# A change to a kernel

A Trainium2 kernel in Tile for eight cores. Each change is traced through the code before it is run; then its result is given, and at the end why.

## The reference

~~~python
import jax
import jax.numpy as jnp
from jax import lax
import numpy as np
D_MODEL = 1024
BATCH = 1
SEQ = 512
DEPTH = 2
CHUNK = 64
N_META = 16
N_HEADS_A = 8
HEAD_DIM = 64
D_A = N_HEADS_A * HEAD_DIM
N_IDX_HEADS = 8
IDX_DIM = HEAD_DIM
TOPK_MAX = 256
POOL_WINDOWS = (2, 4, 8, 16)
N_POOL_GROUPS = len(POOL_WINDOWS)
D_B = D_MODEL // 2
POOL_GROUP_DIM = D_B // N_POOL_GROUPS
Q_BLOCK = 128
ROPE_THETA = 10000.0
EPS = 1e-6
NEG_INF = -1e30
IN_WIDTHS = (D_A, HEAD_DIM, HEAD_DIM, D_A, D_B, D_B, N_IDX_HEADS * IDX_DIM, IDX_DIM, N_IDX_HEADS, 2 * D_MODEL)
D_IN = sum(IN_WIDTHS)
kernel_name = 'hybrid_dsa_pool_gated_block'
def rms_norm(x, g):
    xf = x.astype(jnp.float32)
    y = xf * lax.rsqrt(jnp.mean(xf * xf, axis=-1, keepdims=True) + EPS)
    return (y * g.astype(jnp.float32)).astype(x.dtype)
def rope_tables(length, dim):
    inv_freq = 1.0 / (ROPE_THETA ** (jnp.arange(0, dim, 2, dtype=jnp.float32) / dim))
    ang = jnp.arange(length, dtype=jnp.float32)[:, None] * inv_freq[None, :]
    ang = jnp.concatenate([ang, ang], axis=-1)
    return jnp.cos(ang), jnp.sin(ang)
def apply_rope(x, cos, sin):
    half = x.shape[-1] // 2
    xf = x.astype(jnp.float32)
    rot = jnp.concatenate([-xf[..., half:], xf[..., :half]], axis=-1)
    return (xf * cos + rot * sin).astype(x.dtype)
def chunk_id(pos):
    return jnp.where(pos < N_META, 0, 1 + (pos - N_META) // CHUNK)
def indexer_sparse_attention(q, k, v, q_idx, k_idx, w_idx, k_top):
    B, T = q.shape[0], q.shape[1]
    n_blk = -(-T // Q_BLOCK)
    t_pad = n_blk * Q_BLOCK
    def to_blocks(a):
        a = jnp.pad(a, [(0, 0), (0, t_pad - T)] + [(0, 0)] * (a.ndim - 2))
        return jnp.moveaxis(a.reshape((B, n_blk, Q_BLOCK) + a.shape[2:]), 1, 0)
    key_chunk = chunk_id(jnp.arange(T))
    query_chunk = chunk_id(jnp.arange(t_pad)).reshape(n_blk, Q_BLOCK)
    k_idx_f = k_idx.astype(jnp.float32)
    idx_scale = (N_IDX_HEADS ** -0.5) * (IDX_DIM ** -0.5)
    attn_scale = HEAD_DIM ** -0.5
    gather = jax.vmap(lambda table, ids: table[ids])
    def one_block(args):
        qb, qib, wib, qcb = args
        s = jnp.einsum('bqhd,bkd->bqhk', qib.astype(jnp.float32), k_idx_f)
        score = jnp.einsum('bqhk,bqh->bqk', jax.nn.relu(s), wib.astype(jnp.float32) * idx_scale)
        visible = key_chunk[None, :] <= qcb[:, None]
        score = jnp.where(visible[None], score, NEG_INF)
        _, sel = lax.top_k(score, k_top)
        valid = key_chunk[sel] <= qcb[None, :, None]
        kg = gather(k, sel)
        vg = gather(v, sel)
        logits = jnp.einsum('bqhd,bqkd->bqhk', qb, kg).astype(jnp.float32) * attn_scale
        logits = jnp.where(valid[:, :, None, :], logits, NEG_INF)
        p = jax.nn.softmax(logits, axis=-1).astype(vg.dtype)
        return jnp.einsum('bqhk,bqkd->bqhd', p, vg)
    out = lax.map(one_block, (to_blocks(q), to_blocks(q_idx), to_blocks(w_idx), query_chunk))
    return jnp.moveaxis(out, 0, 1).reshape(B, t_pad, N_HEADS_A, HEAD_DIM)[:, :T]
def multiscale_pool(u, pool_w, pool_b, pool_s):
    B, T, C = u.shape
    G = POOL_GROUP_DIM
    uf = u.astype(jnp.float32)
    cs = jnp.concatenate([jnp.zeros((B, 1, C), jnp.float32), jnp.cumsum(uf, axis=1)], axis=1)
    t1 = jnp.arange(1, T + 1, dtype=jnp.float32)
    means = []
    for g, w in enumerate(POOL_WINDOWS):
        csg = cs[..., g * G:(g + 1) * G]
        lag = jnp.concatenate([jnp.zeros((B, w, G), jnp.float32), csg[:, :T + 1 - w]], axis=1)
        cnt = jnp.minimum(t1, float(w))
        means.append((csg[:, 1:] - lag[:, 1:]) / cnt[None, :, None])
    pooled = (jnp.concatenate(means, axis=-1) - uf).astype(u.dtype).reshape(B, T, N_POOL_GROUPS, G)
    mixed = jnp.einsum('btgc,gcd->btgd', pooled, pool_w) + pool_b.reshape(N_POOL_GROUPS, G)
    return mixed.reshape(B, T, C) * pool_s
def hybrid_layer(x, norm_g, w_in, qn_g, kn_g, pool_w, pool_b, pool_s, w_a, w_b, w_out, cos, sin, k_top):
    B, T, _ = x.shape
    h = rms_norm(x, norm_g)
    proj = jnp.einsum('btd,de->bte', h, w_in)
    q, k, v, gate_a, u_b, gate_b, q_idx, k_idx, w_idx, merge = jnp.split(
        proj, np.cumsum(IN_WIDTHS)[:-1].tolist(), axis=-1)
    cos_h, sin_h = cos[:, None, :], sin[:, None, :]
    q = apply_rope(rms_norm(q.reshape(B, T, N_HEADS_A, HEAD_DIM), qn_g), cos_h, sin_h)
    k = apply_rope(rms_norm(k, kn_g), cos, sin)
    q_idx = apply_rope(q_idx.reshape(B, T, N_IDX_HEADS, IDX_DIM), cos_h, sin_h)
    k_idx = apply_rope(k_idx, cos, sin)
    attn = indexer_sparse_attention(q, k, v, q_idx, k_idx, w_idx, k_top).reshape(B, T, D_A)
    y_a = jnp.einsum('bte,ed->btd', attn * jax.nn.silu(gate_a), w_a)
    pooled = multiscale_pool(u_b, pool_w, pool_b, pool_s)
    y_b = jnp.einsum('bte,ed->btd', pooled * jax.nn.silu(gate_b), w_b)
    g_a, g_b = jnp.split(jax.nn.sigmoid(merge), 2, axis=-1)
    return x + jnp.einsum('btd,de->bte', g_a * y_a + g_b * y_b, w_out)
def setup_float32(seed: int = 0) -> dict:
    key = jax.random.key(0)
    ks = jax.random.split(key, 12)
    def nrm(k, shape, scale):
        return scale * jax.random.normal(k, shape, jnp.float32)
    return {
        'x': nrm(ks[0], (BATCH, SEQ, D_MODEL), 1.0),
        'meta_tokens': nrm(ks[1], (N_META, D_MODEL), 1.0),
        'norm_gain': 1.0 + nrm(ks[2], (DEPTH, D_MODEL), 0.05),
        'w_in': nrm(ks[3], (DEPTH, D_MODEL, D_IN), D_MODEL ** -0.5),
        'q_norm_gain': 1.0 + nrm(ks[4], (DEPTH, HEAD_DIM), 0.05),
        'k_norm_gain': 1.0 + nrm(ks[5], (DEPTH, HEAD_DIM), 0.05),
        'pool_w': nrm(ks[6], (DEPTH, N_POOL_GROUPS, POOL_GROUP_DIM, POOL_GROUP_DIM), POOL_GROUP_DIM ** -0.5),
        'pool_b': nrm(ks[7], (DEPTH, D_B), 0.02),
        'pool_scale': 1.0 + nrm(ks[8], (DEPTH, D_B), 0.1),
        'w_branch_a': nrm(ks[9], (DEPTH, D_A, D_MODEL), D_A ** -0.5),
        'w_branch_b': nrm(ks[10], (DEPTH, D_B, D_MODEL), D_B ** -0.5),
        'w_out': nrm(ks[11], (DEPTH, D_MODEL, D_MODEL), D_MODEL ** -0.5),
    }
def reference_float32(x, meta_tokens, norm_gain, w_in, q_norm_gain, k_norm_gain, pool_w, pool_b, pool_scale,
              w_branch_a, w_branch_b, w_out):
    B, S, _ = x.shape
    k_top = min(TOPK_MAX, S // 4)
    meta = jnp.broadcast_to(meta_tokens.astype(x.dtype)[None], (B, N_META, D_MODEL))
    h = jnp.concatenate([meta, x], axis=1)
    T = S + N_META
    cos, sin = rope_tables(T, HEAD_DIM)
    for l in range(DEPTH):
        h = hybrid_layer(h, norm_gain[l], w_in[l], q_norm_gain[l], k_norm_gain[l], pool_w[l], pool_b[l],
                         pool_scale[l], w_branch_a[l], w_branch_b[l], w_out[l], cos, sin, k_top)
    return h[:, N_META:]
_drawn_inputs = setup_float32
def setup_float32(seed=0):
    import zlib
    import numpy as np
    out = dict(_drawn_inputs(seed))
    spreads = {}
    factors = {'q_norm_gain': 8.0, 'k_norm_gain': 8.0, 'pool_b': 6.016}
    for name, (base, spread) in spreads.items():
        noise = np.random.default_rng([zlib.crc32(name.encode()), seed]).standard_normal(out[name].shape)
        drawn = base * np.exp(spread * noise) if base else spread * noise
        out[name] = jnp.asarray(drawn.astype(out[name].dtype))
    for name, factor in factors.items():
        out[name] = (out[name] * factor).astype(out[name].dtype)
    return out
def setup_inputs():
    return {k: jnp.asarray(v).astype(jnp.bfloat16) for k, v in setup_float32(0).items()}
def reference(**inputs):
    out = reference_float32(**{k: v.astype(jnp.float32) for k, v in inputs.items()})
    return jax.tree.map(lambda v: v.astype(jnp.bfloat16), out)
~~~

## The kernel

This version passes the check below. Parts that the changes do not touch are left out, as marked.

~~~python
import ml_dtypes
import numpy as np
from concourse import mybir
import concourse.bass as bass
from concourse.dve_ops import TENSOR_TENSOR_REDUCE_ADD_MIN
BF = mybir.dt.bfloat16
F16 = mybir.dt.float16
F32 = mybir.dt.float32
F32R = mybir.dt.float32r
A = mybir.AluOpType
AF = mybir.ActivationFunctionType
GROUPS = [list(range(8))]
NT = 80
# ... lines 14 to 17 left out
def _core_tables():
    inv = (1.0 / (np.float32(10000.0) ** (np.arange(0, 64, 2, dtype=np.float32) / np.float32(64)))).astype(np.float32)
    tab = np.zeros((8, 128, 160 + 264 + 1), np.float32)
    for c in range(8):
        pos = np.concatenate([16 + 64 * c + np.arange(64), np.arange(16)]).astype(np.float32)
        ang = (pos[:, None] * inv[None, :]).astype(np.float32)
        cos, sin = np.cos(ang).astype(np.float32).T, np.sin(ang).astype(np.float32).T
        tab[c, :, 0:80] = np.concatenate([cos, cos, cos, cos], 0)
        tab[c, :, 80:160] = np.concatenate([sin, sin, sin, sin], 0)
        for half in range(2):
            own = (64 * np.arange(8)[:, None] + 32 * half + np.arange(32)[None, :]).reshape(-1)
            order = (1, -1)[half]
            idx = np.concatenate([16 + own, 8 * half + np.arange(8)][::order])
            vis = np.concatenate([own // 64 <= c, np.ones(8, bool)][::order])
            tab[c, 64 * half : 64 * half + 64, 160:424] = np.where(vis, -(idx * 1e-30), -1e30)[None, :]
        tab[c, :, 424] = c >= 4
    return tab.reshape(8 * 128, 425)
def _common_tables():
    ident = np.eye(128, dtype=np.float32)
    q = np.arange(128) % 64
    pair = (q[:, None] == q[None, :]).astype(np.float32)
    rot = np.zeros((128, 128), np.float32)
# ... lines 40 to 43 left out
    rotd = np.zeros((128, 128), np.float32)
    rotd[0:64, 0:64] = rotd[0:64, 64:128] = rot[0:64, 0:64]
    sel_a, sel_b = pair.copy(), pair.copy()
    sel_a[64:], sel_b[:64] = 0.0, 0.0
    swd = np.zeros((128, 128), np.float32)
    swd[0:64] = sel_a[0:64][np.arange(64) ^ 32]
    return np.concatenate([ident, sel_a, rot, rotd, swd, sel_b], 1).astype(ml_dtypes.bfloat16)
def _pool_table():
    inv = np.zeros((4, 16), np.float32)
    for g, w in enumerate((2, 4, 8, 16)):
        inv[g] = w / np.minimum(np.arange(1, 17), w)
    return np.broadcast_to(inv.reshape(1, 64), (128, 64)).astype(np.float32)
def kernel(tc, ins, outs):
    nc = tc.nc
    ctab = nc.inline_tensor(_core_tables(), name="core_tab")
    gtab = nc.inline_tensor(_common_tables(), name="common_tab")
    itab = nc.inline_tensor(_pool_table(), name="pool_tab")
    nc.scalar.preload_act_table_set("natural_log_exp_and_others")
    pid_sp = nc.sync.partition_id()
    pid_g = nc.gpsimd.partition_id()
    with (
        tc.sbuf_pool(name="const", bufs=1) as cst,
# ... lines 66 to 68 left out
        tc.psum_pool(name="pj", bufs=4) as ppj,
        tc.psum_pool(name="lg", bufs=2) as plg,
        tc.manual_schedule(),
    ):
        V, S, P, T = nc.vector, nc.scalar, nc.gpsimd, nc.tensor
        w_in = ins["w_in"]
        def pj(shape, dt=F32):
            return ppj.tile(shape, dt, name="pj", tag="pj")
        def lg(shape):
            return plg.tile(shape, F32, name="lg", tag="lg")
        xr = cst.tile([NT, 1024], BF, name="xr")
        nc.sync.dma_start(out=xr[0:64, :], in_=ins["x"][0])
        gb = cst.tile([128, 768], BF, name="gb")
        S.dma_start(out=gb[:], in_=gtab[:, :])
        nc.sync.dma_start(out=xr[64:80, :], in_=ins["meta_tokens"][:, :])
        sv0 = cst.tile([16, 128], BF, name="sv0")
        S.dma_start(out=sv0[:], in_=ins["norm_gain"].rearrange("l (k p) -> (l k) p", p=128))
        sg4 = cst.tile([4, 64], BF, name="sg4")
        def wsrc(l, a, b):
            return w_in[l].rearrange("(k p) n -> p k n", p=128)[:, :, a if b is None else slice(a, b)]
        W = [dict(), dict()]
        def load_w(l, key, gated=True):
            d = W[l]
            def dma(o, i):
                if gated:
                    P.memset(o[0:1, 0, 0:1], 0.0)
# ... lines 95 to 103 left out
            elif key == "U":
                t = wp.tile([128, 8, 512], BF, name="WU")
                dma(t[:], wsrc(l, 1152, 1664))
            elif key == "G":
                t = wp.tile([128, 8, 384], BF, name="WG")
                dma(t[:, :, 0:128], wsrc(l, bass.ds(pid_sp * 128 + (pid_sp >> 2) * 512 + 640, 128), None))
                dma(t[:, :, 128:384], wsrc(l, bass.ds(pid_sp * 256 + 2760, 256), None))
# ... lines 111 to 113 left out
            elif key == "B":
                t = wp.tile([128, 4, 1024], BF, name="WB")
                dma(t[:], ins["w_branch_b"][l].rearrange("(k p) n -> p k n", p=128))
            elif key == "O":
                t = wp.tile([128, 8, 1024], BF, name="WO")
                for hf in range(2):
                    s = slice(512 * hf, 512 * hf + 512)
# ... lines 121 to 123 left out
        ct = cst.tile([128, 425], F32, name="ct")
        nc.sync.dma_start(out=ct[:], in_=ctab[bass.ds(pid_sp * 128, 128), :])
        load_w(0, "Q", False)
        P.dma_start(out=sg4[0:2, :], in_=ins["q_norm_gain"][:, :])
        P.dma_start(out=sg4[2:4, :], in_=ins["k_norm_gain"][:, :])
        pw = cst.tile([128, 8, 128], BF, name="pw")
        ps2 = cst.tile([128, 2], BF, name="ps2")
        psc = cst.tile([128, 2], F32, name="psc")
        pb4 = cst.tile([4, 2, 128], BF, name="pb4")
        pws = cst.tile([128, 8, 128], F16, name="pws")
        pbs = cst.tile([4, 2, 128], F16, name="pbs")
        ind = cst.tile([4, 4, NT], F16, name="ind")
        invt = cst.tile([128, 64], F32, name="invt")
        onesr = cst.tile([128, 128], F32R, name="onesr")
        V.memset(onesr[:].bitcast(F32), 1.0 / 1024.0)
        blkr = cst.tile([128, 128], F32R, name="blkr")
        V.memset(blkr[:].bitcast(F32), 0.0)
        V.memset(blkr[0:64, 0:64].bitcast(F32), 1.0 / 64.0)
        V.memset(blkr[64:128, 64:128].bitcast(F32), 1.0 / 64.0)
        ones1 = cst.tile([128, 1], F32, name="ones1")
        V.memset(ones1[:], 1.0)
        neg = cst.tile([128, 1], F32, name="neg")
        V.memset(neg[:], -1.0)
        mm = cst.tile([128, 16 * NR - 126], F32, name="mm")
        V.memset(mm[:], -1e29)
        epsc = cst.tile([128, 2], F32, name="epsc")
        V.memset(epsc[:, 0:1], EPS)
        V.memset(epsc[:, 1:2], float(np.log(0.125)))
        zer = cst.tile([128, 512], BF, name="zer")
# ... lines 153 to 156 left out
                T.matmul(t[:], lhsT=zer[:, 0:128], rhs=zer[:], start=True, stop=True)
        pe_busy(7)
        def pe_fill(n):
            t = pj([128, 512])
# ... lines 161 to 168 stand in the diff
        gf = cst.tile([128, 640], F32, name="gf")
        ident, rot = gf[:, 0:128], gf[:, 256:384]
        dup, rotd, swd = gf[0:64, 128:256], gf[0:64, 384:512], gf[0:64, 512:640]
        invc = invt[:].rearrange("p (g t) -> p g t", g=4)
        cosT, sinT, vmask = ct[:, 0:80], ct[:, 80:160], ct[:, 160:424]
        id16 = cst.tile([128, 128], F16, name="id16")
        vec = cst.tile([128, 40], F32, name="vec")
        ps = pj([128, 16], BF)
        T.transpose(ps[:], sv0[:], idb[0:16, 0:16])
        V.tensor_copy(vec[:, 0:16], ps[:])
        xp = []
        for hf in range(2):
            ps = pj([128, 4, NT], BF)
            for k in range(4):
                f = 4 * hf + k
                T.transpose(ps[:, k, :], xr[:, f * 128 : (f + 1) * 128], idb[0:NT, 0:NT])
            xp.append(ps)
        xT = wk2.tile([128, 8, NT], F32, name="xT")
        g4 = cst.tile([64, 4], F32, name="g4")
        def small_vectors(step):
            if step == 1:
                ps = pj([128, 2, 4])
# ... lines 191 to 194 left out
            ps = pj([64, 4], BF)
# ... lines 196 to 198 left out
        def scaled_tables(l):
            cs = cst.tile([128, 4, NT], F32, name=f"cs{l}")
            for i in (1, 0):
                for j, tab in enumerate((cosT, sinT)):
                    col = 32 + 4 * i + 2 * j + l
                    P.tensor_scalar(out=cs[:, 2 * i + j, :], in0=tab, scalar1=vec[:, col : col + 1], scalar2=None, op0=A.mult)
            css.append(cs)
        def bc(ap, n):
# ... lines 207 to 213 stand in the diff
            V.tensor_tensor(out=xg[:, c, :], in0=src, in1=vec[:, 8 * l + c.start : 8 * l + c.stop].unsqueeze(2).broadcast_to([128, c.stop - c.start, NT]), op=A.mult)
        def norm_half(hf, src, l, sq, xg):
            s = halves[hf]
            S.activation(out=sq[:, s, :], in_=src, func=AF.Square)
            norm_gain(xg, src, l, s)
        def norm_tiles():
            sq = wk.tile([128, 8, NT], F32R, name="sq", tag="LS")
            xg = wk.tile([128, 8, NT], F32, name="xg", tag="t25b")
# ... lines 222 to 225 left out
        for l in range(2):
            last = l == 1
            Wl = W[l]
            nt = 64 if last else NT
            ps = pj([128, NT])
# ... lines 231 to 233 left out
            rstd = wk.tile([128, NT], F32, name="rstd")
            S.activation(out=rstd[:], in_=ps[:], func=AF.Ln, bias=epsc[:, 0:1])
            S.activation(out=rstd[:], in_=rstd[:], func=AF.Exp, scale=-0.5)
            if l == 0:
                V.tensor_copy(gf[:], gb[:, 0:640])
                V.tensor_copy(id16[:], idb)
                V.tensor_copy(ind[:], idb[0:4, 0:4].unsqueeze(2).broadcast_to([4, 4, NT]))
            h32 = wk.tile([128, 8, NT], F32, name="h32", tag="t25a")
            hi = wk.tile([128, 8, NT], F16, name="hi")
            lo = wk.tile([128, 8, NT], F16, name="lo")
            for s in halves:
                V.tensor_tensor(out=h32[:, s, :], in0=xg[:, s, :], in1=bc(rstd[:], 4), op=A.mult)
                S.copy(out=hi[:, s, :], in_=h32[:, s, :])
            for s in halves:
                V.tensor_tensor(out=lo[:, s, :], in0=h32[:, s, :], in1=hi[:, s, :], op=A.subtract)
            if l == 0:
                for hf in range(2):
                    S.copy(out=xT[:, halves[hf], :], in_=xp[hf][:])
            hio = wk.tile([128, 8, 64], F16, name="hio")
            P.tensor_copy(hio[:], hi[:, :, 0:64])
            def proj(out, lhs, n=NT, parts=(0, 1)):
# ... lines 255 to 269 left out
            RV = wk.tile([128, 9, 128], F32, name="RV")
            RV16 = RV[:].bitcast(F16)
# ... lines 272 to 277 left out
            with tc.collective(replica_groups=GROUPS, shared_outs=shared, sems=len(shared)) as cc:
# ... lines 279 to 295 left out
                cc.remote_dma_broadcast_einops(KIr, kir[:].rearrange("p j f -> p (j f)"), remote_sem=cc.sems[0], repeat="R p f -> S p R f")
                cc.wait_inc(cc.sems[0], 16, acquire=[KIr])
                cc.remote_dma_broadcast_einops(hall[:].rearrange("p r k f -> p r (k f)"), hio[:].rearrange("p k f -> p (k f)"), remote_sem=cc.sems[1], repeat="R p f -> S p R f")
# ... lines 299 to 368 left out
                def score_mm(h):
# ... lines 370 to 382 left out
                    else:
                        V.tensor_scalar(out=Sc[:], in0=R[:], scalar1=w, scalar2=None, op0=A.mult)
                    acc_s[c] = Sc[:]
                send16 = send[:].bitcast(F16)
                rawk = wk.tile([64, NT], F32, name="rawk")
                vT = wk.tile([64, 16], F16, name="vT")
                for h in range(8):
                    score_mm(h)
                    if last and h in (1, 2):
                        S.copy(out=xs[hp[h - 1], :], in_=xrow[h - 1][:].rearrange("p a b -> p (a b)"))
                    if h == 3:
                        ps0 = pj([64, NT])
# ... lines 395 to 399 left out
                    elif h == 6:
                        S.copy(out=rawk[:], in_=ps0[:])
                        psv = pj([64, NT])
                        proj(psv[:], cols(WQ, 576, 64), parts=rest)
                Sc = wk.tile([128, 264], F32, name="Sc")
                V.tensor_tensor(out=Sc[:], in0=acc_s[0], in1=acc_s[1], op=A.add)
                Sc = Sc[:]
                psq2 = pj([128, 4, NT])
                for p in range(4):
                    proj(psq2[:, p, 0:nt], cols(WQ, 128 * p, 128), n=nt)
                qraw = wk.tile([128, 4, nt], F32, name="qraw")
                S.copy(out=qraw[:], in_=psq2[:, :, 0:nt])
                qsq = wk.tile([128, 4, nt], F32R, name="qsq")
                S.activation(out=qsq[:], in_=psq2[:, :, 0:nt], func=AF.Square)
                psk = pj([128, 2, NT])
                T.matmul(psk[:, 0, :], lhsT=dup, rhs=rawk[:], start=True, stop=True)
                T.matmul(psk[:, 1, :], lhsT=rotd, rhs=rawk[:], start=True, stop=True)
                psr = pj([128, 4, nt])
                T.matmul(psr[:].rearrange("p a b -> p (a b)"), lhsT=rot, rhs=qraw[:].rearrange("p a b -> p (a b)"), start=True, stop=True)
                ksq = wk.tile([128, NT], F32R, name="ksq")
                S.activation(out=ksq[:], in_=psk[:, 0, :], func=AF.Square)
                k2 = wk.tile([128, 4, NT], F32, name="k2")
                S.copy(out=send16[0:64, 128:192], in_=psv[:, 0:64])
                S.copy(out=vT[:], in_=psv[:, 64:80])
                psu = pj([128, 4, NT])
                for p in range(2):
                    proj(psu[:, p, :], cols(WU, 128 * p, 128), parts=rest)
                psb = pj([128, NT])
                T.matmul(psb[:], lhsT=blkr[:], rhs=ksq[:], start=True, stop=True)
                krs = wk.tile([128, NT], F32, name="krs")
                S.activation(out=krs[:], in_=psb[:], func=AF.Ln, bias=epsc[:, 0:1])
                S.activation(out=krs[:], in_=krs[:], func=AF.Exp, scale=-0.5)
                for p in range(2, 4):
# ... lines 433 to 443 stand in the diff
                def gate_tile(t):
                    ps = pj([128, 512])
                    gate_mm(ps, t, 0)
                    gate_mm(ps, t, 1)
                    return ps
                def sigmoid_steps(out, src, tmp):
                    return (
                        lambda: S.activation(out=tmp, in_=src, func=AF.Exp, scale=-1.0),
                        lambda: S.activation(out=tmp, in_=tmp, func=AF.Ln, bias=1.0),
                        lambda: S.activation(out=out, in_=tmp, func=AF.Exp, scale=-1.0),
                    )
                def sigmoid(out, src, tmp):
                    S.activation(out=tmp, in_=src, func=AF.Exp, scale=-1.0)
                    S.activation(out=tmp, in_=tmp, func=AF.Ln, bias=1.0)
                    S.activation(out=out, in_=tmp, func=AF.Exp, scale=-1.0)
                psx = pj([128, 512])
                psn, gmm = psx[:, 0 : 4 * nt].rearrange("p (a b) -> p a b", a=4), psx[:, 320:368].rearrange("p (a b) -> p a b", a=3)
                T.matmul(psn, lhsT=blkr[:], rhs=qsq[:], start=True, stop=True, skip_group_check=True)
                if not last:
                    for t in range(3):
                        for k in range(8):
                            T.matmul(gmm[:, t, :], lhsT=WG[:, k, 128 * t : 128 * t + 128], rhs=hi[:, k, 64:80], start=k == 0, stop=k == 7, skip_group_check=True)
                rq = wk.tile([128, 4, nt], F32, name="rq")
                S.activation(out=rq[:], in_=psn, func=AF.Ln, bias=epsc[:, 0:1])
                S.activation(out=rq[:], in_=rq[:], func=AF.Exp, scale=-0.5, bias=epsc[:, 1:2])
                if not last:
                    P.tensor_scalar(out=psc[:], in0=ps2[:], scalar1=-1.0, scalar2=ct[:, 424:425], op0=A.add, op1=A.mult)
# ... lines 471 to 477 stand in the diff
                hooks = {
                    1: lambda: V.tensor_tensor(out=q1[:, 0], in0=qraw[:], in1=bc(cs[:, 0, 0:nt], 4), op=A.mult),
                    2: lambda: V.tensor_tensor(out=k2[:, 0:2, :], in0=psk[:], in1=cs[:, 2:4, :], op=A.mult),
                    3: lambda: V.tensor_tensor(out=q1[:, 1], in0=psr[:], in1=bc(cs[:, 1, 0:nt], 4), op=A.mult),
# ... lines 482 to 495 left out
                P.tensor_tensor(out=k2[:, 2, :], in0=k2[:, 0, :], in1=k2[:, 1, :], op=A.add)
                P.tensor_tensor(out=k2[:, 3, :], in0=k2[:, 2, :], in1=krs[:], op=A.mult)
                P.tensor_copy(send16[:, 0:64], k2[:, 3, 0:64])
                P.tensor_tensor(out=send16[:, 64:128], in0=k2[:, 3, 0:64], in1=send16[:, 0:64], op=A.subtract)
                cc.remote_dma_broadcast_einops(RV[:, 1:9, :], send[:], remote_sem=cc.sems[2], repeat="R p f -> S p R f")
                cc.wait_inc(cc.sems[2], 16, acquire=[RV[:, 1:9, :]])
                load_w(l, "B")
                load_w(l, "A")
                qs = wk.tile([128, 4, nt], F32, name="qs")
                QH = wk.tile([128, 4, 2, 64], F16, name="QH")
                QHm = wk.tile([128, 4, 2, 16], F16, name="QHm")
# ... lines 507 to 516 stand in the diff
                def split_lo(X, c):
                    P.tensor_tensor(out=X[64:128, :, 1, :], in0=qs[64:128, :, c], in1=X[64:128, :, 0, :], op=A.subtract)
                    P.tensor_tensor(out=X[64:128, :, 0, :], in0=qs[0:64, :, c], in1=X[0:64, :, 0, :], op=A.subtract)
                graw = wk.tile([128, 8, 64], F32, name="graw")
                th0 = wk.tile([128, 8, 64], F32, name="th0")
                th1 = wk.tile([128, 8, 64], F32, name="th1")
                S.activation(out=graw[:].rearrange("p a b -> p (a b)"), in_=gate0[:], func=AF.Copy, scale=psc[:, l : l + 1])
                sg0 = sigmoid_steps(th0[:], gate0[:].rearrange("p (r f) -> p r f", r=8), th0[:])
                if last:
                    sg0[0]()
                split_hi(QH, slice(0, 64))
                split_lo(QH, slice(0, 64))
                if not last:
# ... lines 530 to 553 stand in the diff
                    cc.wait_inc(cc.sems[3], 16, acquire=[rcv[:]])
                    load_w(l, "O")
                    if l == 0:
                        for key in "IQ":
                            load_w(1, key)
                Vt = wk.tile([128, 5, 2, 64], F16, name="Vt")
                def v_tiles():
                    psv = pj([128, 5, 64])
                    for t in range(4):
                        for j in range(4):
                            T.matmul(psv[32 * j : 32 * j + 32, t, :], lhsT=RV16[0:64, 1 + 4 * (t % 2) + j, 128 + 32 * (t // 2) : 160 + 32 * (t // 2)], rhs=id16[0:64, 0:64], start=True, stop=True, tile_position=(0, 32 * j), skip_group_check=True)
                    T.matmul(psv[0:16, 4, :], lhsT=vT[0:64, :], rhs=id16[0:64, 0:64], start=True, stop=True, skip_group_check=True)
                    return psv
                def v_evac(psv, copy):
                    copy(out=Vt[:, 0:4], in_=psv[:, 0:4, :].unsqueeze(2).broadcast_to([128, 4, 2, 64]))
                    copy(out=Vt[0:16, 4], in_=psv[0:16, 4, :].unsqueeze(1).broadcast_to([16, 2, 64]))
                Ls = {}
                def logits(p):
                    L = lg([128, 1024])
                    Ls[p] = L[:, 240:768]
                    for o, n, src in (
                        (240, 256, lambda j: RV16[:, 1:9, 64 * j : 64 * j + 32]),
                        (496, 16, lambda j: khm[:, j, :]),
                        (512, 256, lambda j: RV16[:, 1:9, 64 * j + 32 : 64 * j + 64]),
                    ):
                        for j in range(2):
                            T.matmul(L[:, o : o + n], lhsT=QH[:, p], rhs=src(j), start=j == 0, stop=j == 1, skip_group_check=True)
                gate1 = gate_tile(1)
                psv = v_tiles()
                gate2 = gate_tile(2)
                logits(0)
# ... lines 585 to 603 stand in the diff
                if last:
                    v_evac(psv, lambda out, in_: S.copy(out=out, in_=in_))
# ... lines 606 to 614 stand in the diff
                thr = wk.tile([128, 4], F32, name="thr")
                V.tensor_tensor(out=mm[:, 0 : LN - LO + 1], in0=m8[:, LO - 1 : LN], in1=m8x[:, LO - 1 : LN][:, ::-1], op=A.min)
# ... lines 617 to 622 stand in the diff
                else:
                    msc = pj([128, 512])
                    pf, pm_, pst = msc[0:1, 0:1], msc[:, 16:32], msc[0:16, 128:256]
                T.matmul(pf, lhsT=thr[:, 1:2], rhs=ones1[:], start=True, stop=True, skip_group_check=True)
# ... lines 627 to 629 left out
                def mask(flag=False):
                    for hf in range(2):
                        V.tensor_scalar(out=M[hp[hf], 264 * hf : 264 * hf + 264], in0=Sc[hp[hf], :], scalar1=thr[hp[hf], 0:1], scalar2=-1e30, op0=A.is_lt, op1=A.mult)
# ... lines 633 to 639 left out
                def ttr(p):
# ... lines 641 to 643 left out
                    Ps[p] = wk.tile([128, 528], F16, name=f"P{p}")
                    return lambda: S.activation(out=Ps[p][:], in_=Lm[:], func=AF.Exp, scale=-1.0, bias=st[:, 0:1], accum_out=st[:, 1:2]), Lm
# ... lines 646 to 662 left out
                    V.reduce_max(out=thr[:, 0:1], in_=sw[:, 0:128], axis=mybir.AxisListType.X)
                    V.tensor_scalar(out=thr[:, 0:1], in0=thr[:, 0:1], scalar1=-1e29, scalar2=None, op0=A.max)
                    mask()
                    ttr_op(0, Lm0)
# ... lines 667 to 680 stand in the diff
                def diag(p):
                    dgs[p] = wk.tile([128, 128], F16, name=f"dg{p}")
                    normalize(dgs[p], sts[p][:, 1:2])
                PTm = wk.tile([16, 4, 2, 64], F16, name="PTm")
                pts = {}
                def sm_tr(p):
                    pts[p] = pt = lg([128, 512])
                    for hf in range(2):
                        for i in range(2):
                            T.matmul(pt[:, 256 * hf + 128 * i : 256 * hf + 128 * i + 128], lhsT=Ps[p][:, 272 * hf + 128 * i : 272 * hf + 128 * i + 128], rhs=dgs[p][:], start=True, stop=True, skip_group_check=True)
                    PTs[p] = wk.tile([128, 4, 2, 64], F16, name=f"PT{p}")
                def sm_meta(g):
                    o = po2[0:16, 256:512]
                    for p in (2 * g, 2 * g + 1):
                        T.matmul(o[:, 128 * (p % 2) : 128 * (p % 2) + 128], lhsT=Ps[p][:, 256:272], rhs=dgs[p][:], start=True, stop=True, skip_group_check=True)
                    S.copy(out=PTm[:, 2 * g : 2 * g + 2].rearrange("p a b c -> p (a b c)"), in_=o)
# ... lines 697 to 703 left out
                def sm_pv(p):
                    o = po[:, p].rearrange("p a b -> p (a b)")
                    for t in range(4):
                        T.matmul(o, lhsT=Vt[:, t].rearrange("k a b -> k (a b)"), rhs=PTs[p][:, t].rearrange("k b c -> k (b c)"), start=p == 0 and t == 0, stop=False, skip_group_check=True)
                def sm_pv_meta():
                    T.matmul(po[:].rearrange("p a b c -> p (a b c)"), lhsT=Vt[0:16, 4].rearrange("k a b -> k (a b)"), rhs=PTm[:].rearrange("k a b c -> k (a b c)"), start=False, stop=True, skip_group_check=True)
                vcopy = lambda out, in_: V.tensor_copy(out, in_)
                scopy = lambda out, in_: S.copy(out=out, in_=in_)
                z = wk.tile([128, 8, nt], F16, name="z")
                za2 = wk.tile([128, 8, nt], F16, name="za2")
                zb2 = wk.tile([128, 8, nt], F16, name="zb2")
                zb = wk.tile([128, 4, nt], F16, name="zb")
                def branch_mm(key, src, hf, pool=pj):
                    ps = pool([128, 4, nt])
                    for j in range(4):
                        f = 4 * hf + j
                        for k in range(4):
                            T.matmul(ps[:, j, :], lhsT=Wl[key][:, k, 128 * f : 128 * f + 128], rhs=src[:, k, :], start=k == 0, stop=k == 3)
                    return ps
                def branch_gate(key, ps, dst, hf):
                    o = (0 if key == "A" else 4) + 2 * hf
                    V.tensor_tensor(out=dst[:, halves[hf], :].rearrange("p (r j) f -> p r j f", j=2), in0=ps[:].rearrange("p (r j) f -> p r j f", j=2), in1=rcv[:, o : o + 2, 1:3, :], op=A.mult)
# ... lines 726 to 734 stand in the diff
                        r = hp[h]
                        if part == 0:
# ... lines 737 to 746 stand in the diff
                    v_evac(psv, vcopy)
                e1()
                logits(3)
# ... lines 750 to 757 stand in the diff
                        for j in range(2):
# ... lines 759 to 782 stand in the diff
                    dm = wk.tile([128, 128], F16, name="dm")
                    normalize(dm, mst[:, 2:3])
                sm_tr(2)
                sm_evac(2, vcopy)
                sm_tr(3)
                sm_evac(3, scopy)
                sm_meta(1)
                if not last:
# ... lines 791 to 802 stand in the diff
                if not last:
                    T.matmul(pom, lhsT=Vt[0:16, 4].rearrange("k a b -> k (a b)"), rhs=PmT[:], start=True, stop=True, skip_group_check=True)
                if last:
                    branch_gate("B", bps[0], zb2, 0)
                gate_za(0)
                if not last:
                    gate_za(2)
                if last:
# ... lines 811 to 817 stand in the diff
                        branch_gate("B", bps[hf], zb2, hf)
                aps = [branch_mm("A", za, hf) for hf in range(2)]
                for hf in range(2):
                    branch_gate("A", aps[hf], za2, hf)
                    V.tensor_tensor(out=z[:, halves[hf], :], in0=za2[:, halves[hf], :], in1=zb2[:, halves[hf], :], op=A.add)
                if not last:
                    xn = wk2.tile([128, 8, NT], F32, name="xT")
                    sq, xg = norm_tiles()
                    pieces = (slice(0, 4), slice(4, 7), slice(7, 8))
                    acc = [pool([128, 4, NT]) for pool in (pj, pj, lg)]
                    def out_mm(i, hf):
                        c = pieces[i]
                        for f in range(c.start, c.stop):
                            for k in range(4 * hf, 4 * hf + 4):
                                T.matmul(acc[i][:, f - c.start, :], lhsT=Wl["O"][:, k, 128 * f : 128 * f + 128], rhs=z[:, k, :], start=k == 0 and f == c.start, stop=k == 7, skip_group_check=True)
                    for i in range(3):
                        out_mm(i, 0)
                    for i, c in enumerate(pieces):
                        out_mm(i, 1)
                        V.scalar_tensor_tensor(out=xn[:, c, :], in0=acc[i][:, 0 : c.stop - c.start, :], scalar=1.0, in1=xT[:, c, :], op0=A.mult, op1=A.add)
# ... lines 838 to 842 left out
                else:
# ... lines 844 to 846 left out
                    acc = [pj([128, 256]) for _ in pieces]
                    def out_mm(i, hf):
                        c0, n = pieces[i]
                        for k in range(4 * hf, 4 * hf + 4):
                            for h in range(2):
                                c = 512 * h + c0
                                T.matmul(acc[i][hp[h], 0:n], lhsT=z[:, k, 0:64], rhs=Wl["O"][:, k, c : c + n], start=k == 0, stop=k == 7, skip_group_check=True)
                    for i in range(3):
                        out_mm(i, 0)
                    for i, (c0, n) in enumerate(pieces):
                        out_mm(i, 1)
                        o = ob[:, c0 // 256, c0 % 256 : c0 % 256 + n]
                        V.scalar_tensor_tensor(out=o, in0=acc[i][:, 0:n], scalar=1.0, in1=xs[:, c0 : c0 + n], op0=A.mult, op1=A.add)
                        dstt = shared[4 + i]
                        cc.remote_dma_broadcast_einops(dstt, o, remote_sem=cc.sems[4 + i], repeat="R p f -> S p R f")
# ... lines 862 to 865 left out
~~~

## The check

Each version is built for the chip and then run in the instruction-level simulator with its race detector on. The run must end, and the outputs must be finite and agree with the reference within bounds. A version can fail by a data race, a semaphore race, a deadlock, NaN or inf, wrong values, a read of memory that it has not written, or a refusal by the build. The simulator fills memory that was never written with NaN and refuses most reads of bytes that still belong to an earlier tile. Tile gives a tile its slot at its first write; tiles of one tag take their slots in the order in which the code first writes them, while other ready work may be reordered; a deadlock over slots is found when the kernel is built. The race detector takes semaphore waits and drains, with what follows from them, as order. Queue order serves between TensorE's matmuls and transposes, except in the row-tile case below; on another engine it does not order a compute instruction's write after an earlier compute instruction's read, whatever the distance. It also counts as data races, when nothing orders them, two engines on one PSUM bank and 32-partition quadrant, reads included; two matmuls from different row tiles of one tiling mode into one bank and quadrant; and two Pool instructions in which different Q7 cores both read or both write the same 16 partitions, the cores being counted from each operand's start partition. A wait on an engine's compute instruction covers its earlier compute instructions. Most reads of SBUF or PSUM bytes last written under another tensor's name are refused, padding included.

## Change 1, to the kernel above

~~~diff
--- before.py
+++ after.py
@@ -161,8 +161,11 @@
             for _ in range(n):
                 T.matmul(t[:], lhsT=zer[:, 0:128], rhs=zer[:], start=True, stop=True)
         QI = cst.tile([128, 4, 2, 64], F16, name="QI")
-        U = cst.tile([128, 4, 112], F32, name="U")
-        P.memset(U[:], 0.0)
+        Um = cst.tile([128, 4, 32], F32, name="Um")
+        P.memset(Um[:], 0.0)
+        AA = cst.tile([128, 13, 32], F32, name="AA")
+        P.memset(AA[:], 0.0)
+        pwn = cst.tile([128, 8, 128], F16, name="pwn")
         send = wk.tile([128, 128], F32, name="send")
         P.memset(send[64:128, 64:96], 0.0)
         idb, sel = gb[:, 0:128], (gb[:, 128:256], gb[:, 640:768])
@@ -207,7 +210,8 @@
             return ap.unsqueeze(1).broadcast_to([ap.shape[0], n, ap.shape[1]])
         def scale_pool(l):
             for g in range(4):
-                S.activation(out=pws[:, 4 * l + g], in_=pw[:, 4 * l + g], func=AF.Copy, scale=0.5 / (1 << g))
+                P.tensor_scalar(out=pws[:, 4 * l + g], in0=pw[:, 4 * l + g], scalar1=0.5 / (1 << g), scalar2=None, op0=A.mult)
+            P.tensor_scalar(out=pwn[:, 4 * l : 4 * l + 4], in0=pw[:, 4 * l : 4 * l + 4], scalar1=-0.5, scalar2=None, op0=A.mult)
         halves = [slice(0, 4), slice(4, 8)]
         hp = [slice(0, 64), slice(64, 128)]
         def norm_gain(xg, src, l, c):
@@ -433,11 +437,13 @@
                     proj(psu[:, p, :], cols(WU, 128 * p, 128), parts=rest)
                 S.copy(out=send16[:, 192:256].rearrange("p (g t) -> p g t", g=4), in_=psu[:, :, 48:64])
                 S.copy(out=RV16[:, 0, 192:256].rearrange("p (g t) -> p g t", g=4), in_=psu[:, :, 64:80])
-                S.copy(out=U[:, :, 48:112], in_=psu[:, :, 0:64])
-                S.copy(out=U[:, :, 16:32], in_=psu[:, :, 64:80])
-                UW = wk.tile([128, 4, NT], F32, name="UW")
-                for g in range(4):
-                    S.activation(out=UW[:, g, :], in_=psu[:, g, :], func=AF.Copy, scale=float(2 << g))
+                U16 = wk.tile([128, 4, 80], F16, name="U16")
+                S.copy(out=U16[:, :, 16:80], in_=psu[:, :, 0:64])
+                if not last:
+                    UW = wk.tile([128, 4, 16], F32, name="UW")
+                    S.copy(out=Um[:, :, 16:32], in_=psu[:, :, 64:80])
+                    for g in range(4):
+                        S.activation(out=UW[:, g, :], in_=psu[:, g, 64:80], func=AF.Copy, scale=float(2 << g))
                 def gate_mm(ps, t, g):
                     for k in range(4 * g, 4 * g + 4):
                         T.matmul(ps[:], lhsT=WG[:, k, 128 * t : 128 * t + 128], rhs=hall[:, :, k, :], start=k == 0, stop=k == 7)
@@ -471,7 +477,6 @@
                     P.tensor_scalar(out=psc[:], in0=psc[:], scalar1=1.0, scalar2=None, op0=A.add)
                     thm = wk.tile([128, 2, 3, 16], F32, name="thm")
                     sigmoid(thm[:, 0], gmm, thm[:, 0])
-                    scale_pool(0)
                     S.activation(out=thm[:, 1, 0, :], in_=gmm[:, 0, :], func=AF.Copy, scale=psc[:, l : l + 1])
                 gate0 = gate_tile(0)
                 q1 = wk.tile([128, 2, 4, nt], F32, name="q1")
@@ -507,10 +512,19 @@
                 khm = wk.tile([128, 2, 16], F16, name="khm")
                 P.tensor_copy(khm[:, 0, :], k2[:, 3, 64:80])
                 P.tensor_tensor(out=khm[:, 1, :], in0=k2[:, 3, 64:80], in1=khm[:, 0, :], op=A.subtract)
-                if not last:
-                    P.tensor_copy(pbs[:], pb4[:])
                 P.tensor_tensor(out=qs[:], in0=q1[:, 0], in1=q1[:, 1], op=A.add)
                 P.tensor_tensor(out=qs[:], in0=qs[:], in1=rq[:], op=A.mult)
+                if not last:
+                    a1, a2, a3, a4 = AA[:, 0:4], AA[:, 4:7], AA[:, 8:10], AA[:, 12:13]
+                    o = slice(16, 32)
+                    P.tensor_tensor(out=a1[:, :, o], in0=Um[:, :, o], in1=Um[:, :, 15:31], op=A.add)
+                    P.tensor_tensor(out=a2[:, :, o], in0=a1[:, 1:4, o], in1=a1[:, 1:4, 14:30], op=A.add)
+                    P.tensor_tensor(out=a3[:, :, o], in0=a2[:, 1:3, o], in1=a2[:, 1:3, 12:28], op=A.add)
+                    P.tensor_tensor(out=a4[:, :, o], in0=a3[:, 1:2, o], in1=a3[:, 1:2, 8:24], op=A.add)
+                    pmm = wk.tile([128, 4, 16], F32, name="pmm")
+                    pooled = wk.tile([128, 4, 16], F16, name="pooled")
+                    P.tensor_tensor(out=pmm[:], in0=AA[:, 0:13:4, o], in1=invc, op=A.mult)
+                    P.tensor_tensor(out=pooled[:], in0=pmm[:], in1=UW[:], op=A.subtract)
                 def split_hi(X, c, copy=S.copy):
                     copy(out=X[:, :, 0, :], in_=qs[:, :, c])
                     copy(out=X[0:64, :, 1, :], in_=X[64:128, :, 0, :])
@@ -530,24 +544,6 @@
                     sg0[0]()
                 sg0[1]()
                 sg0[2]()
-                AA = wk.tile([128, 13, 112], F32, name="AA")
-                a1, a2, a3, a4 = AA[:, 0:4], AA[:, 4:7], AA[:, 8:10], AA[:, 12:13]
-                asel = AA[:, 0:13:4]
-                def pool_sums(part):
-                    if part == 0:
-                        P.tensor_copy(U[:, :, 32:48], RV16[:, bass.ds(pid_g, 1), 192:256].rearrange("p o (g t) -> p (o g) t", g=4))
-                        P.tensor_tensor(out=a1[:, :, 1:112], in0=U[:, :, 1:112], in1=U[:, :, 0:111], op=A.add)
-                        return
-                    P.tensor_tensor(out=a2[:, :, 3:112], in0=a1[:, 1:4, 3:112], in1=a1[:, 1:4, 1:110], op=A.add)
-                    P.tensor_tensor(out=a3[:, :, 7:112], in0=a2[:, 1:3, 7:112], in1=a2[:, 1:3, 3:108], op=A.add)
-                    P.tensor_tensor(out=a4[:, :, 15:112], in0=a3[:, 1:2, 15:112], in1=a3[:, 1:2, 7:104], op=A.add)
-                pooled = wk.tile([128, 4, nt], F16, name="pooled")
-                def pool_diff():
-                    P.tensor_tensor(out=pooled[:, :, 0:64], in0=asel[:, :, 48:112], in1=UW[:, :, 0:64], op=A.subtract)
-                    if not last:
-                        pmm = wk.tile([128, 4, 16], F32, name="pmm")
-                        P.tensor_tensor(out=pmm[:], in0=asel[:, :, 16:32], in1=invc, op=A.mult)
-                        P.tensor_tensor(out=pooled[:, :, 64:80], in0=pmm[:], in1=UW[:, :, 64:80], op=A.subtract)
                 sga, sgb = rcv[:, 0:4, 0, :], rcv[:, 4:8, 0, :]
                 def exchange_gates():
                     cc.remote_dma_broadcast_einops(rcv[:].rearrange("p r t f -> p r (t f)"), snd[:].rearrange("p r t f -> p r (t f)"), remote_sem=cc.sems[3], rearrange="R P S F -> S P R F")
@@ -585,19 +581,17 @@
                 def merge_steps(t, ps):
                     return sigmoid_steps(snd[:, :, t, 0:64], ps[:].rearrange("p (r f) -> p r f", r=8), th1[:])
                 def finish_gates():
-                    pool_sums(0)
+                    P.tensor_copy(U16[:, :, 0:16], RV16[:, bass.ds(pid_g, 1), 192:256].rearrange("p o (g t) -> p (o g) t", g=4))
                     P.tensor_tensor(out=snd[:, :, 0, 0:64], in0=th0[:], in1=graw[:], op=A.mult)
                     if not last:
                         P.tensor_copy(snd[:, :, 1:3, 64:80], thm[:, 0, 1:3, :].unsqueeze(1).broadcast_to([128, 8, 2, 16]))
                         P.tensor_tensor(out=snd[:, :, 0, 64:80], in0=thm[:, 0, 0:1, :].broadcast_to([128, 8, 16]), in1=thm[:, 1, 0:1, :].broadcast_to([128, 8, 16]), op=A.mult)
                         split_hi(QHm, slice(64, 80), P.tensor_copy)
                         split_lo(QHm, slice(64, 80))
-                    pool_sums(1)
-                    if last:
-                        pool_diff()
                     exchange_gates()
                     if not last:
-                        pool_diff()
+                        P.tensor_copy(pbs[:], pb4[:])
+                        scale_pool(0)
                         scaled_tables(1)
                 for step in merge_steps(1, gate1):
                     step()
@@ -606,9 +600,8 @@
                 sg2 = merge_steps(2, gate2)
                 sg2[0]()
                 sg2[1]()
-                if last:
-                    sg2[2]()
-                    finish_gates()
+                sg2[2]()
+                finish_gates()
                 m8x = wk.tile([128, LN], F32, name="m8x")
                 for hf in range(2):
                     V.tensor_copy(m8x[hp[hf], :], m8[hp[1 - hf], :])
@@ -617,6 +610,7 @@
                 V.tensor_tensor(out=thr[:, 1:2], in0=m8[:, LN - 1 : LN], in1=m8x[:, LO - 1 : LO], op=A.is_gt)
                 V.reduce_max(out=thr[:, 0:1], in_=mm[:], axis=mybir.AxisListType.X)
                 if last:
+                    psp = pj([128, 4, nt])
                     po = pj([128, 4, 2, 64])
                     msc = po2 = pj([128, 512])
                     pf = po2[0:1, 128:129]
@@ -667,14 +661,10 @@
                 if not last:
                     po = pj([128, 4, 2, 64])
                     po2 = pj([128, 512])
-                if last:
-                    psp = po2[:, 256:512].rearrange("p (a b) -> p a b", a=4)
                 pom = po2[:, 128:256].rearrange("p (a b c) -> p a b c", a=4, b=2)
                 def fill(n):
                     for _ in range(n):
                         T.matmul(po[:].rearrange("p a b c -> p (a b c)"), lhsT=zer[:, 0:128], rhs=zer[:], start=True, stop=True, skip_group_check=True)
-                if last:
-                    fill(3)
                 def normalize(out, tot):
                     V.reciprocal(out=tot, in_=tot)
                     V.tensor_scalar(out=out[:], in0=id16[:], scalar1=tot, scalar2=None, op0=A.mult)
@@ -726,9 +716,19 @@
                 def branch(key, src, dst, hf):
                     branch_gate(key, branch_mm(key, src, hf), dst, hf)
                 def pool_mix():
-                    T.matmul(psp if last else psp[:], lhsT=pbs[:, l, :], rhs=ind[:, :, 0:nt], start=True, stop=False, skip_group_check=True)
+                    T.matmul(psp[:], lhsT=pbs[:, l, :], rhs=ind[:, :, 0:nt], start=True, stop=False, skip_group_check=True)
                     for g in range(4):
-                        T.matmul(psp[:, g, :], lhsT=pws[:, 4 * l + g, :], rhs=pooled[:, g, :], start=False, stop=True, skip_group_check=True)
+                        for sh in range(2 << g):
+                            T.matmul(psp[:, g, 0:64], lhsT=pws[:, 4 * l + g, :], rhs=U16[:, g, 16 - sh : 80 - sh], start=False, stop=False, skip_group_check=True)
+                        if not last:
+                            T.matmul(psp[:, g, 64:80], lhsT=pws[:, 4 * l + g, :], rhs=pooled[:, g, :], start=False, stop=True, skip_group_check=True)
+                    for g in range(4):
+                        T.matmul(psp[:, g, 0:64], lhsT=pwn[:, 4 * l + g, :], rhs=U16[:, g, 16:80], start=False, stop=True, skip_group_check=True)
+                zc = wk.tile([128, 4, nt], F32, name="zc")
+                def zb_gate():
+                    P.tensor_tensor(out=zb[:], in0=zc[:], in1=sgb, op=A.mult)
+                    if not last:
+                        scale_pool(1)
                 za = wk.tile([128, 4, nt], F16, name="za")
                 def gate_za(part):
                     for h in range(2):
@@ -737,10 +737,11 @@
                             V.tensor_tensor(out=za[r, :, 0:64], in0=po[r, :, h, :], in1=sga[r, :, 0:64], op=A.mult)
                         else:
                             V.tensor_tensor(out=za[r, :, 64:80], in0=pom[r, :, h, :], in1=sga[r, :, 64:80], op=A.mult)
+                if last:
+                    pool_mix()
+                    S.copy(out=zc[:], in_=psp[:])
+                    zb_gate()
                 e0()
-                if not last:
-                    sg2[2]()
-                    finish_gates()
                 logits(2)
                 e1, _ = ttr(1)
                 if not last:
@@ -750,8 +751,6 @@
                 e2, _ = ttr(2)
                 e2()
                 e3, _ = ttr(3)
-                if last:
-                    pool_mix()
                 diag(0)
                 if not last:
                     for p in range(4):
@@ -759,24 +758,24 @@
                             T.matmul(msc[32 * p : 32 * p + 32, 16:32], lhsT=QHm[:, p], rhs=khm[:, j, :], start=j == 0, stop=j == 1, tile_position=(0, 32 * p), skip_group_check=True)
                 e3()
                 if not last:
+                    psp = pj([128, 4, nt])
+                    pool_mix()
                     mst = wk.tile([128, 3], F32, name="mst")
                     V.reduce_max(out=mst[:, 0:1], in_=pm_, axis=mybir.AxisListType.X)
                     V.tensor_scalar(out=mst[:, 1:2], in0=mst[:, 0:1], scalar1=-1.0, scalar2=None, op0=A.mult)
-                fill(1 if last else 3)
+                if last:
+                    bps = [branch_mm("B", zb, 0)]
                 sm_tr(0)
                 diag(1)
-                if last:
-                    V.tensor_tensor(out=zb[:], in0=psp, in1=sgb, op=A.mult)
                 if not last:
                     Pm = wk.tile([128, 16], F16, name="Pm")
                     S.activation(out=Pm[:], in_=pm_, func=AF.Exp, bias=mst[:, 1:2], accum_out=mst[:, 2:3])
-                fill(2)
+                    S.copy(out=zc[:], in_=psp[:])
+                    zb_gate()
                 sm_evac(0, vcopy)
                 sm_tr(1)
                 sm_evac(1, scopy)
                 sm_meta(0)
-                if last:
-                    bps = [branch_mm("B", zb, 0)]
                 diag(2)
                 diag(3)
                 if not last:
@@ -791,12 +790,8 @@
                     T.matmul(pst, lhsT=Pm[:], rhs=dm[:], start=True, stop=True, skip_group_check=True)
                     PmT = wk.tile([16, 4, 2, 16], F16, name="PmT")
                     S.copy(out=PmT[:].rearrange("p a b c -> p (a b c)"), in_=pst)
-                    psp = pj([128, 4, nt])
-                    pool_mix()
                 sm_pv(0)
                 sm_pv(1)
-                if not last:
-                    V.tensor_tensor(out=zb[:], in0=psp[:], in1=sgb, op=A.mult)
                 sm_pv(2)
                 sm_pv(3)
                 sm_pv_meta()
@@ -811,7 +806,6 @@
                     bps.append(branch_mm("B", zb, 1))
                     branch_gate("B", bps[1], zb2, 1)
                 else:
-                    scale_pool(1)
                     bps = [branch_mm("B", zb, 0, lg)]
                     bps.append(branch_mm("B", zb, 1, lg))
                     for hf in range(2):
~~~

### Trace

1. Hunks in order.
- `@161`: `U` [128,4,112] F32 is replaced by `Um` [128,4,32], `AA` [128,13,32] (both memset to 0 on Pool) and `pwn` [128,8,128] F16, all in `cst`.
- `@207`: `scale_pool` moves from ScalarE to Pool and also writes `pwn` with scalar `-0.5`.
- `@433`: psu evacuation now writes `U16` [128,4,80] F16; `Um` and a 16-column `UW` are written only when `not last`.
- `@471`: `scale_pool(0)` is removed there.
- `@507`: the `pbs` copy is removed; the meta window sums `a1..a4`, `pmm` and `pooled` [128,4,16] are added.
- `@530`: `pool_sums` and `pool_diff` are removed.
- `@585`, `@606`: the halo copy goes into `U16`; `pbs` and `scale_pool(0)` follow the exchange; `finish_gates` runs early in both layers.
- `@617`, `@667`: for the last layer `psp` is its own `pj` tile; `fill(3)` is removed.
- `@726`: `pool_mix` does the windows by shifted matmuls and adds `zc` and `zb_gate`.
- The rest: new places for `pool_mix`, `zb_gate` and `branch_mm("B", zb, 0)`; fills and the old `zb` VectorE ops are removed.

2. `Um`/`AA`. Columns 0:16 of both come from the memsets; `S.copy(out=Um[:, :, 16:32], in_=psu[:, :, 64:80])` fills the rest. `a1` reads Um 16:32 and 15:31. `a2` reads `a1[:, 1:4, 14:30]`, where columns 14 and 15 are zero. `a3` reads 12:28 of a2 and `a4` reads 8:24 of a3, so the lowest index is 8, inside the memset. Slots 0, 4, 8 and 12 from `AA[:, 0:13:4, o]` are a1 of group 0, a2's first (group 1), a3's first (a2 index 1, group 2) and a4 (a3 index 1, group 3). The windows are 2, 4, 8 and 16 on the right groups.

3. Meta result. `pmm` is sum·w/cnt by `inv[g] = w / np.minimum(...)`, and `UW` is w·u by `scale=float(2 << g)`. Thus `pooled` is w(mean − u), and `pws` carries `0.5 / (1 << g)` = 1/w. The meta columns give pw·(mean − u), which matches the reference.

4. `U16` bounds and owner. Columns 16:80 come from ScalarE, 0:16 from Pool's `P.tensor_copy(U16[:, :, 0:16], RV16[:, bass.ds(pid_g, 1), 192:256]...)`. For g=0 the shifts are 0 and 1, slices 16:80 and 15:79. For g=2 the last shift is 7, slice 9:73. For g=3 the last is 15, slice 1:65. All are in bounds and written. RV index pid_g is slot 0 (own meta) on core 0 and core pid−1 otherwise, since `RV[:, 1:9, :]` holds the cores in order; the wait on `cc.sems[2]` is issued earlier. Closed.

5. Text result, the same algebra. The shifted matmuls use `pws`, giving pw·Σu/w, which is pw·mean: w terms, `range(2 << g)`. The subtraction is `T.matmul(psp[:, g, 0:64], lhsT=pwn[:, 4 * l + g, :], rhs=U16[:, g, 16:80], ...)`, once per group. Question: does `pwn` hold −pw? The line reads `scalar1=-0.5`, so it adds −0.5·pw·u.

6. Test against the former form. It was `asel − UW` with UW = w·u, times `pws` = pw/w: coefficient −1 on u. Any unseen scaling of `pw` would enter both `pws` and `pwn` alike, so it cannot repair a ratio of 1 to −0.5. The loop does not drop a term to compensate either: g=0 has sh 0 and 1, giving 0.5u_t + 0.5u_{t−1} − 0.5u_t = 0.5u_{t−1}, while the reference needs 0.5u_{t−1} − 0.5u_t. For g=3 the result is mean − 0.5u instead of mean − u. The fault is real in every group, every text column and both layers.

7. Size of the error. u is a projection of a normalized row with weights of scale 1/√1024, so it is about unit size; pool_w keeps the scale, so `mixed` is off by about 0.5. After silu, w_b, the sigmoid and w_out that leaves an error on the order of 0.1 per layer in an output of about unit size. Layer 1 also selects keys from a wrong h. The exact bound is not printed, but an error of several percent is far above fp16 or bf16 rounding.

8. Bank and flags in `pool_mix`. `psp` is 4·80·4 = 1280 bytes, one bank. The bias matmul with start=True covers every column; all later ones have start=False, so they add, as the Trainium skill's PSUM page states for set bits. No other group starts in that bank.

9. `pj` slots, bufs=4. Last layer: `po2` (pf), `psp`, `bps[0]`, then `po` at `sm_pv`. gate1 and gate2 are read out by the first step of their sigmoid, and psv by `v_evac`, before those. `psp` is released by `S.copy(out=zc[:], in_=psp[:])`, which does not wait for anything behind it. `bps[1]` can take that slot. Layer 0: `msc`, `psp`, `po2`, `po`; four at once at most. No cycle shows.

10. Removed fills. `po` is now first written by `sm_pv(0)` with `start=p == 0 and t == 0`; that clears the bank's bits, so p=1..3 overwrite on their first matmul and add afterwards. `sm_pv_meta` covers all columns. Nothing read is left unwritten.

11. Engine legality. `zb_gate` on Pool reads `zc` and `sgb`, both SBUF; ScalarE moves `psp` out of PSUM first, so Pool touches no PSUM. The operands of `pool_mix`'s matmuls are F16 on both sides. `scale_pool` on Pool has SBUF operands only.

12. Pool queue order. In `finish_gates` for layer 0, `pbs` and `scale_pool(0)` come after `exchange_gates`, whose `load_w` memsets wait on readers already issued earlier (the projections with WQ). `pool_mix` follows after `e3()`. In layer 1 `scale_pool(1)` was issued in layer 0's `zb_gate`, and it writes 4:8 while layer 0 reads 0:4. `snd` is complete before the exchange, since `sg2[2]()` precedes `finish_gates()`. No wait is left without its increment.

13. Ranking. No race, slot cycle, illegal operand or unwritten read was found in the printed lines. The certain fault is the −0.5 factor in `pwn`, which leaves half of u in the pooled text rows on every schedule. The numbers stay finite, so the forecast is a run to the end with outputs that disagree with the reference.

Verdict before the run: it gives wrong values (chance of passing: 4 in 100).

### Result

The version gave wrong values.

~~~text
AssertionError: relative error 3.065454e-01 > 2e-2
assert 0.306545375426669 < 0.02
~~~

## Trying a fix

Steps 5 and 6 found this fault. The relative error 3.065454e-01 against 2e-2 fits `scalar1=-0.5` in `pwn`, which leaves half of u in every text column. The factor must be -1.0; one edit serves both layers, since `scale_pool` is the only writer of `pwn`.

~~~diff
--- before.py
+++ after.py
@@ -212,5 +212,5 @@
             for g in range(4):
                 P.tensor_scalar(out=pws[:, 4 * l + g], in0=pw[:, 4 * l + g], scalar1=0.5 / (1 << g), scalar2=None, op0=A.mult)
-            P.tensor_scalar(out=pwn[:, 4 * l : 4 * l + 4], in0=pw[:, 4 * l : 4 * l + 4], scalar1=-0.5, scalar2=None, op0=A.mult)
+            P.tensor_scalar(out=pwn[:, 4 * l : 4 * l + 4], in0=pw[:, 4 * l : 4 * l + 4], scalar1=-1.0, scalar2=None, op0=A.mult)
         halves = [slice(0, 4), slice(4, 8)]
         hp = [slice(0, 64), slice(64, 128)]
~~~

With -1.0 the shifted matmuls give pw times the mean and `pwn` takes off pw times u, as the meta columns already do. No tile, count, wait or instruction changes, and negating bf16 weights into F16 adds little rounding. The run already reached the comparison, so a build fault is excluded. What remains is a second wrong value hidden under the large error, such as rounding in `U16` that shifts key selection. Chance of passing: 93 in 100.

The patched version passed the check.

The run confirms the cause and the cure: with -1.0 in `pwn` the outputs agree within the bound, and no second fault shows (the patched version was not run on a chip). The patch adds no order and gives up no part of the change. It does not show how much rounding `U16` adds. `pwn` has one writer and serves both layers, so the code shows no other place to mend.

## Why change 1 failed

The rule comes from `multiscale_pool` in the reference: the pooled value is the mean minus u, so u needs the coefficient −1 beside the mean. Before the change `pool_diff` subtracted w·u from the window sum ahead of the matmul, and one weight, `pws`, scaled both terms by 1/w; the change gives the subtracted u a weight of its own, `pwn`, which has to carry the whole −1. A chip would compute the same wrong sum, since the constant is in the code (not run).

The trace in hindsight. The forecast was right. Steps 5 and 6 decided it, by comparing `scalar1=-0.5` with the former `UW`, where u had the coefficient −1.

Step 4 closes the halo read with "the wait on `cc.sems[2]` is issued earlier". `wait_inc` by default executes nothing and holds no engine; the Pool read of `RV16` waits because it lies in `acquire=[RV[:, 1:9, :]]`, or, on core 0, reads this core's own slot 0, which Tile orders after the ScalarE copy. The read is still safe.

Step 7 guessed "on the order of 0.1 per layer"; the measured relative error after two layers is about 0.31, and the bound, unknown then, is 0.02. Step 12 leans on `load_w` lines that are partly left out.

The failing result by itself settles that the run reached the comparison and that the error exceeds the bound. The pass of the patched version, which differs in one constant, bears out the trace's finding of no race, slot cycle or unwritten read.

To carry over. When a subtraction is folded into a chain of accumulating matmuls, write out each term's coefficient from the weight's scale times the operand's scale, and compare every one with the reference, the subtracted term included.
